# A change to a kernel

A Trainium2 kernel in raw Bass. Each change is traced through the code before it is run; then its result is given, and at the end why.

## The inputs

From the reference program:

~~~python
D_MODEL = 1024
BATCH = 1
SEQ = 1024
DEPTH = 2
CHUNK = 64
Q_BLOCK = 128
F32 = jnp.float32
HEAD_DIM = 64
N_HEADS_SB = 8
N_HEADS_FOX = 8
FORGET_BIAS = 3.0
N_HEADS_DSA = 16
DSA_LATENT = 192
DSA_ROPE = 64
DSA_KEY_DIM = DSA_ROPE + DSA_LATENT
DSA_V_HEAD = 64
IDX_HEADS = 16
IDX_DIM = 64
IDX_TOPK = 256
IDX_SCALE = (IDX_HEADS * IDX_DIM) ** -0.5
ROPE_THETA = 500000.0
D_FF = 2816
CONV_WIDTH = 3
LN_EPS = 1e-5
ALPHA = (2 * DEPTH) ** 0.25
BETA = (8 * DEPTH) ** -0.25
W_IN_AB = 3 * (N_HEADS_SB + N_HEADS_FOX) * HEAD_DIM + N_HEADS_FOX
W_IN_C = N_HEADS_DSA * DSA_KEY_DIM + DSA_ROPE + DSA_LATENT + IDX_HEADS * IDX_DIM + IDX_DIM + IDX_HEADS
kernel_name = 'hybrid_stickbreak_fox_dsa_convffn'
_drawn_inputs = setup_inputs
def setup_inputs(seed: int = 0) -> dict:
    key = jax.random.key(seed)
    ks = jax.random.split(key, 32)
    nrm = lambda k, shape, scale: jax.random.normal(k, shape, F32) * scale
    offsets = jax.random.randint(ks[1], (BATCH, 1), 0, 4096, dtype=jnp.int32)
    positions = (offsets + jnp.arange(SEQ, dtype=jnp.int32)[None, :]).astype(jnp.int32)
    inp = {'x': nrm(ks[0], (BATCH, SEQ, D_MODEL), 1.0), 'positions': positions}
    d_in = D_MODEL ** -0.5
    inp['l0_w_in'] = nrm(ks[2], (D_MODEL, W_IN_AB), d_in)
    inp['l0_b_f'] = FORGET_BIAS + nrm(ks[3], (N_HEADS_FOX,), 0.1)
    inp['l0_w_o'] = nrm(ks[4], (D_MODEL, D_MODEL), d_in * BETA)
    inp['l0_ln1_g'] = 1.0 + nrm(ks[5], (D_MODEL,), 0.02)
    inp['l0_ln1_b'] = nrm(ks[6], (D_MODEL,), 0.02)
    inp['l0_w_up'] = nrm(ks[7], (D_MODEL, 2 * D_FF), d_in)
    inp['l0_conv_w'] = nrm(ks[8], (CONV_WIDTH, D_FF), CONV_WIDTH ** -0.5)
    inp['l0_conv_b'] = nrm(ks[9], (D_FF,), 0.02)
    inp['l0_w_down'] = nrm(ks[10], (D_FF, D_MODEL), D_FF ** -0.5 * BETA)
    inp['l0_ln2_g'] = 1.0 + nrm(ks[11], (D_MODEL,), 0.02)
    inp['l0_ln2_b'] = nrm(ks[12], (D_MODEL,), 0.02)
    inp['l1_w_in'] = nrm(ks[13], (D_MODEL, W_IN_C), d_in)
    inp['l1_w_uv'] = nrm(ks[14], (N_HEADS_DSA, DSA_LATENT, DSA_V_HEAD), DSA_LATENT ** -0.5)
    inp['l1_w_o'] = nrm(ks[15], (N_HEADS_DSA * DSA_V_HEAD, D_MODEL), (N_HEADS_DSA * DSA_V_HEAD) ** -0.5 * BETA)
    inp['l1_ln1_g'] = 1.0 + nrm(ks[16], (D_MODEL,), 0.02)
    inp['l1_ln1_b'] = nrm(ks[17], (D_MODEL,), 0.02)
    inp['l1_w_up'] = nrm(ks[18], (D_MODEL, 2 * D_FF), d_in)
    inp['l1_conv_w'] = nrm(ks[19], (CONV_WIDTH, D_FF), CONV_WIDTH ** -0.5)
    inp['l1_conv_b'] = nrm(ks[20], (D_FF,), 0.02)
    inp['l1_w_down'] = nrm(ks[21], (D_FF, D_MODEL), D_FF ** -0.5 * BETA)
    inp['l1_ln2_g'] = 1.0 + nrm(ks[22], (D_MODEL,), 0.02)
    inp['l1_ln2_b'] = nrm(ks[23], (D_MODEL,), 0.02)
    return inp
def setup_inputs(seed=0):
    import zlib
    import numpy as np
    out = dict(_drawn_inputs(seed))
    spreads = {}
    factors = {'l0_b_f': 64.0,
     'l0_conv_b': 8.0,
     'l0_ln2_g': 2.688,
     'l1_ln1_g': 2.785,
     'l1_ln1_b': 2.782,
     'l1_conv_b': 8.0,
     'l1_ln2_g': 7.971,
     'l1_ln2_b': 8.211}
    for name, (base, spread) in spreads.items():
        noise = np.random.default_rng([zlib.crc32(name.encode()), seed]).standard_normal(out[name].shape)
        drawn = base * np.exp(spread * noise) if base else spread * noise
        out[name] = __import__('jax').numpy.asarray(drawn.astype(out[name].dtype))
    for name, factor in factors.items():
        out[name] = (out[name] * factor).astype(out[name].dtype)
    return out
~~~

## The kernel

This version passes the check below. Parts that the changes do not touch are left out, as marked.

~~~python
import numpy as np
from contextlib import ExitStack
import concourse.bass as bass
from concourse import mybir
F32 = mybir.dt.float32
BF16 = mybir.dt.bfloat16
I32 = mybir.dt.int32
ALU = mybir.AluOpType
ACT = mybir.ActivationFunctionType
AX = mybir.AxisListType
P = 128
D_MODEL = 1024
SEQ = 1024
DEPTH = 2
KT = D_MODEL // P
TB = SEQ // P
HALF = SEQ // 2
CHUNK = 64
HEAD_DIM = 64
N_SB = 8
N_FOX = 8
N_PAIRS = (N_SB + N_FOX) // 2
# ... lines 23 to 29 left out
IDX_SCALE = float(IDX_HEADS * IDX_DIM) ** -0.5
SB_SCALE = float(HEAD_DIM) ** -0.5
# ... lines 32 to 40 left out
SLOTS = 4
LATE_BLOCKS = list(range(TB // 2, TB))
EARLY_BLOCKS = list(range(TB // 2))
# ... lines 44 to 50 stand in the diff
def batches_through(t):
    return sum(2 if query_block(s) >= 4 else 1 for s in range(t + 1))
BATCHES = batches_through(STEPS - 1)
def since(first, n):
    return first + max(n, 0)
def before(pair, step, back):
    return (pair, step - back) if step >= back else (pair - 1, step - back + STEPS)
def trailing(pair, slot, kind, prev, lag, after_turn=None):
    def behind(k):
        return lag if after_turn is None else TURN_LAG[k] + after_turn
    if kind and slot >= behind(kind):
        return kind, pair, slot - behind(kind)
    if prev and slot < behind(prev):
        return prev, pair - 1, slot - behind(prev) + STEPS
    return None, 0, 0
def wait_if(eng, semaphore, value):
    if not isinstance(value, int) or value > 0:
        eng.wait_ge(semaphore, value)
# ... lines 69 to 73 left out
class Feed:
    def __init__(self, uses, used, dram, pieces, iters, counted=True):
        self.dram, self.pieces, self.iters = dram, pieces, iters
        self.base, self.used_base = dict(uses), dict(used)
        self.order, self.per_iter = [], {s: 0 for s in range(SLOTS)}
        for slot, _ in pieces:
            self.order.append(self.per_iter[slot])
            self.per_iter[slot] += 1
        for s in range(SLOTS):
            uses[s] += iters * self.per_iter[s]
            if counted:
                used[s] += iters * self.per_iter[s]
# ... lines 86 to 88 left out
        slot = self.slot(n)
        return self.base[slot] + i * self.per_iter[slot] + self.order[n]
    def used(self, n, i):
        slot = self.slot(n)
        return self.used_base[slot] + i * self.per_iter[slot] + self.order[n]
def program(nc, t_in, out):
    with ExitStack() as ctx:
        start = (nc.sbuf_base + 63) // 64 * 64
        KB = 1024
        limit = nc.sbuf_usable_end - start
        def sb(name, shape, dt, at):
            size = int(np.prod(shape[1:])) * (2 if dt == BF16 else 4)
            assert at + size <= limit, (name, at + size, limit)
            return nc.alloc_sbuf_tensor_at(name, shape, dt, offset=start + at)
        class Room:
            def __init__(self, at):
                self.at = at
# ... lines 106 to 110 left out
        def sem(name):
            layer_sems.append(nc.alloc_semaphore(name))
            return layer_sems[-1]
# ... lines 114 to 118 left out
        ident = keep("ident", [P, P], F32)
        ident_b = keep("ident_b", [P, P], BF16)
# ... lines 121 to 128 left out
        row_inv = keep("row_inv", [P, 4], F32)
        tiny = keep("tiny", [P, 8], F32)
        ones = keep("ones", [P, 1], F32)
# ... lines 132 to 136 left out
        xt_hi = wroom("xt_hi", [P, KT, SEQ], BF16)
        xt_lo = wroom("xt_lo", [P, KT, SEQ], BF16)
# ... lines 139 to 142 left out
        def banks(b):
            return ps[:, b:b + 2, :].rearrange("p a n -> p (a n)")
        w_loaded = [sem(f"w_loaded{s}") for s in range(SLOTS)]
        w_cast = [sem(f"w_cast{s}") for s in range(SLOTS)]
        w_split = [sem(f"w_split{s}") for s in range(SLOTS)]
        w_used = [sem(f"w_used{s}") for s in range(SLOTS)]
# ... lines 149 to 151 left out
        feed_qkv = Feed(uses, used, lambda n, i: t_in["l0_qkv"][3 * i + n], [(0, 1024), (1, 1024), (2, 1024)],
                        N_PAIRS, counted=False)
# ... lines 154 to 159 left out
        feed_o0 = row_tiles("l0_o", KT)
# ... lines 161 to 168 left out
        feed_o1 = row_tiles("l1_o", KT)
        feed_up1 = strips("l1_up", 4, FT // 2)
        feed_down1 = row_tiles("l1_down", FT)
        def load_piece(sp, feed, n, i):
            slot, cols = feed.pieces[n]
            sp.wait_ge(w_split[slot], feed.use(n, i))
            sp.dma_start(w_stage[slot][:, 0:cols], feed.dram(n, i)).then_inc(w_loaded[slot], 16)
# ... lines 176 to 187 left out
        def split_piece(pool, feed, n, i):
            slot, cols = feed.pieces[n]
            pool.wait_ge(w_loaded[slot], 16 * (feed.use(n, i) + 1))
            pool.wait_ge(w_used[slot], feed.used(n, i))
            pool.tensor_tensor(w_hi[slot][:, 0:cols], w_stage[slot][:, 0:cols], ones[:, 0:1].to_broadcast([P, cols]),
                               ALU.mult).then_inc(w_cast[slot], 1)
            pool.wait_ge(w_cast[slot], feed.use(n, i) + 1)
            pool.tensor_tensor(w_lo[slot][:, 0:cols], w_stage[slot][:, 0:cols], w_hi[slot][:, 0:cols],
                               ALU.subtract).then_inc(w_split[slot], 1)
        def split_first(pool, feed, ns=range(SLOTS)):
# ... lines 198 to 208 left out
        def products(pe, feed, n, i, bank, act_hi, act_lo, k0, k1, first, last):
            slot = feed.slot(n)
            pe.wait_ge(w_split[slot], feed.use(n, i) + 1)
            for k in range(k0, k1):
                wh = w_hi[slot][:, (k - k0) * P:(k - k0 + 1) * P]
                wl = w_lo[slot][:, (k - k0) * P:(k - k0 + 1) * P]
                for m, (w, a) in enumerate(((wh, act_hi), (wh, act_lo), (wl, act_hi))):
# ... lines 216 to 220 left out
        def row_product(pe, feed, n, bank, act_hi, act_lo, b, k, tiles):
            slot = feed.slot(n)
            rows = slice(b * P, (b + 1) * P)
            for m, (a, w) in enumerate(((act_hi, w_hi), (act_hi, w_lo), (act_lo, w_hi))):
                for h in range(2):
# ... lines 226 to 234 stand in the diff
                    pe.wait_ge(*banks_read)
                if j == 0:
                    pe.wait_ge(w_split[feed.slot(n)], feed.use(n, 0) + 1)
                row_product(pe, feed, n, 2 * j, act_hi, act_lo, LATE_BLOCKS[j], n, KT)
        def product_part(pe, feed, n, h, ks):
            slot, bank = feed.slot(n), 2 * n
            for k in ks:
                wh, wl = w_hi[slot][:, k * P:(k + 1) * P], w_lo[slot][:, k * P:(k + 1) * P]
                for m, (w, a) in enumerate(((wh, xt_hi), (wh, xt_lo), (wl, xt_hi))):
# ... lines 244 to 270 left out
        room = Room(arena)
# ... lines 272 to 277 left out
        low = Room(res_at)
# ... lines 279 to 307 left out
        def start_scalar(act):
# ... lines 309 to 312 left out
            for k in range(KT):
                act.wait_ge(s_xt[k], 16)
                act.activation(xt_hi[:, k, :], xt_f[:, k, :], ACT.Copy).then_inc(s_xh, 1)
# ... lines 316 to 318 left out
            act.activation(gate_x[:, :], banks(0)[0:8, :], ACT.Identity, bias=gate_b[:, 0:1]).then_inc(s_gact, 1)
# ... lines 320 to 322 left out
            act.activation(gate_a[:, :], gate_a[:, :], ACT.Exp, scale=-1.0).then_inc(s_gact, 1)
            act.wait_ge(s_gact, 3)
            act.activation(gate_a[:, :], gate_a[:, :], ACT.Ln, bias=1.0).then_inc(s_gact, 1)
        def start_gpsimd(pool):
# ... lines 327 to 354 left out
            pool.tensor_tensor(wf_lo[:, :, :], wf_f[:, :, :], wf_hi[:, :, :], ALU.subtract).then_inc(s_wfl, 1)
# ... lines 356 to 367 left out
        def start_vector(dve):
            for k in range(KT):
                dve.wait_ge(s_xh, k + 1)
                dve.tensor_tensor(xt_lo[:, k, :], xt_f[:, k, :], xt_hi[:, k, :], ALU.subtract).then_inc(s_xl, 1)
# ... lines 372 to 381 left out
            gthen(dve.tensor_tensor_scan(gate_c[:, :], gate_m[:, :], gate_a[:, :], 0.0, ALU.add, ALU.subtract))
            dve.wait_ge(s_const, 6)
            for r in range(3):
                gthen(dve.tensor_copy(gate_p[:, :], gate_c[:, :]))
                gthen(dve.tensor_copy(cum_rows[32 * r:32 * r + 8, :], gate_p[:, :]))
                if r < 2:
# ... lines 388 to 404 stand in the diff
        v_hi, v_lo, nv_hi, nv_lo = [room(n, [P, TB, P], BF16) for n in ("v_hi", "v_lo", "nv_hi", "nv_lo")]
        scratch = Room(room.at)
        pos_i = scratch("pos_i", [P, SEQ], I32)
        pos_f, angle, turns, rope_c, rope_s = [scratch(n, [P, SEQ], F32) for n in
            ("pos_f", "angle", "turns", "rope_c", "rope_s")]
        pt_hi = [room("pt_hi0", [P, TB, 512], BF16), room("pt_hi1", [P, TB // 2, 512], BF16)]
# ... lines 411 to 420 stand in the diff
        s_cur, s_curv, s_pick = sem("qk_current"), sem("v_current"), sem("pick_current")
        half_slots = [(0, 1), (2, 3, 4), (5, 6, 7), (8, 9), (10, 11, 12), (13, 14, 15)]
# ... lines 423 to 448 left out
        def proj_slot(pe, slot, pair):
            for e, slots in enumerate(half_slots):
                if slot in slots:
                    at, of = slots.index(slot), len(slots)
# ... lines 453 to 457 left out
        def proj_dst(e, pair):
            if e < 4:
                hi, lo = ((nq_hi, nq_lo), (nk_hi, nk_lo))[e // 2]
                cols = slice(e % 2 * HALF, (e % 2 + 1) * HALF)
# ... lines 462 to 465 left out
        def proj_evac_hi(act, e, pair):
            hi, _, src = proj_dst(e, pair)
# ... lines 468 to 472 left out
            act.activation(hi, src, ACT.Copy).then_inc(s_pjh, 1)
        def proj_evac_lo(dve, e, pair):
            hi, lo, src = proj_dst(e, pair)
            dve.wait_ge(s_pjh, 6 * pair + e + 1)
            dve.tensor_tensor(lo, src, hi, ALU.subtract).then_inc(s_pjl, 1)
        def make_current_qk(dve, hh, pair):
# ... lines 479 to 481 left out
            other = slice((1 - hh) * HEAD_DIM, (2 - hh) * HEAD_DIM)
            for dst, to, src in ((q_both[hh], rows, nq_hi), (q_both[hh], other, nq_lo), (k_twice[hh], rows, nk_hi),
                                 (k_twice[hh], other, nk_hi), (k_lo, rows, nk_lo)):
                dve.tensor_copy(dst[to, :], src[rows, :]).then_inc(s_cur, 1)
        def make_current_v(dve, hh, pair):
            wait_if(dve, s_pv, 4 * (pair - 1) + 2 * (hh + 1))
            dve.wait_ge(s_pjl, 6 * pair + 6)
            cols = slice(hh * HEAD_DIM, (hh + 1) * HEAD_DIM)
            for dst, src in ((v_hi, nv_hi), (v_lo, nv_lo)):
                dve.tensor_copy(dst[:, :, cols], src[:, :, cols]).then_inc(s_curv, 1)
        def batch_list(t):
            i, at = query_block(t), batches_through(t) - (2 if query_block(t) >= 4 else 1)
            if i < 4:
                return [(at, 0, i + 1)]
            return [(at, 0, 4), (at + 1, 4, i - 3)]
# ... lines 497 to 520 stand in the diff
                src = ps[:, 5 + n % 2, 0:m * P].rearrange("p (b n) -> p b n", b=m)
                return self.pt_hi[g][:, j0:j0 + m, qs:qs + P], self.pt_lo[g][:, j0:j0 + m, qs:qs + P], src
            def write_hi(self, act, pair, t):
                for n, j0, m in batch_list(t):
                    hi, _, src = self.views(t, n, j0, m)
                    if t % 4 == 0 and j0 == 0:
                        wait_if(act, self.group_done, 4 * pair + t // 4 - 1)
                    act.wait_ge(self.made, BATCHES * pair + n + 1)
                    act.activation(hi, src, ACT.Copy).then_inc(self.hi, 1)
            def write_lo(self, dve, pair, t):
                for n, j0, m in batch_list(t):
                    hi, lo, src = self.views(t, n, j0, m)
                    dve.wait_ge(self.hi, BATCHES * pair + n + 1)
                    dve.tensor_tensor(lo, src, hi, ALU.subtract).then_inc(self.lo, 1)
# ... lines 535 to 543 stand in the diff
            k, p, t = trailing(pair, slot, kind, prev, None, after_turn)
            if not k or group_end(t) is None:
                return None
            return p, 2 * (t // 8) + group_end(t)
        def pair_tensor(pe, pair, kind, prev, project):
            for slot in slots_of(kind, prev, 5):
                if kind:
                    t, i, hh = slot, query_block(slot), slot // 8
                    n = (i + 1) * P
                    rows = slice(hh * HEAD_DIM, (hh + 1) * HEAD_DIM)
                    if t % 8 == 0:
                        pe.wait_ge(s_cur, 10 * pair + 5 * (hh + 1))
                        if kind == "fox":
                            pe.wait_ge(s_pick, 2 * (pair - N_SB // 2) + hh + 1)
                    wait_if(pe, s_sfree, STEPS * pair + t - 1)
                    for c in range(0, n, 512):
# ... lines 560 to 563 left out
                        parts = [(q_both[hh][:, qs], k_twice[hh][:, c:c + w]),
# ... lines 565 to 576 left out
                for part, cuts in enumerate((((0, 3), (0, 1)), ((3, TB), (1, TB // 2)))):
# ... lines 578 to 582 left out
                    if g == 0 and part == 0:
                        pe.wait_ge(s_curv, 4 * p + 2 * (hh + 1))
                    if part == 0:
                        pe.wait_ge(turning.lo, BATCHES * p + batches_through(4 * group + 3))
                        wait_if(pe, s_ol, 4 * p + group)
                    for j in range(*cuts[g]):
                        qs = max(0, j - 4) * P if g == 0 else j * P
                        ends = j == (TB, TB // 2)[g] - 1
                        for m, (v, pt) in enumerate(((v_hi, pt_hi), (v_lo, pt_hi), (v_hi, pt_lo))):
                            mm = pe.matmul(ps[hh * 64:hh * 64 + 64, 7, qs:512], v[:, j, hh * 64:hh * 64 + 64],
                                           pt[g][:, j, qs:512], start=(j == 0 and m == 0),
                                           stop=(ends and m == 2), skip_group_check=True)
# ... lines 595 to 615 stand in the diff
                    proj_evac_hi(act, e, p)
                turned, p, at = trailing(pair, slot, kind, prev, None, 1)
                if turned:
                    if prev is None and at == 0:
                        act.wait_ge(s_tabst, 64)
                    turning.write_hi(act, p, at)
                found = group_in(slot, 4, pair, kind, prev)
                if found:
                    p, group = found
                    hi, _, src = mix_views(group, p)
# ... lines 626 to 664 stand in the diff
                t, n = slot, (query_block(slot) + 1) * P
                for e, p in proj_ends(slot, pair, project, prev is None) if kind else ():
                    proj_evac_lo(dve, e, p)
                turned, p, at = trailing(pair, slot, kind, prev, None, 1)
                if turned:
                    turning.write_lo(dve, p, at)
                found = group_in(slot, 4, pair, kind, prev)
                if found:
                    p, group = found
                    hi, lo, src = mix_views(group, p)
                    dve.wait_ge(s_oh, 4 * p + group + 1)
# ... lines 676 to 689 stand in the diff
                                      ALU.max).then_inc(s_mx, 1)
                    dve.wait_ge(s_mx, STEPS * own + t + 1)
                    dve.tensor_scalar(neg_max[:, t % 4:t % 4 + 1], row_max[:, t % 4:t % 4 + 1], -SB_SCALE, None,
                                      ALU.mult).then_inc(s_nm, 1)
# ... lines 694 to 712 stand in the diff
                    elif slot == 1:
                        make_current_v(dve, 0, pair)
# ... lines 715 to 718 left out
        def split_qkv_hi(pool, n, pair):
            pool.wait_ge(w_loaded[n], 16 * (feed_qkv.use(n, pair) + 1))
            pool.wait_ge(s_pj, 6 * (pair - 1) + 2 * (n + 1))
            pool.tensor_tensor(w_hi[n][:, :], w_stage[n][:, :], ones[:, 0:1].to_broadcast([P, KT * P]),
                               ALU.mult).then_inc(w_cast[n], 1)
        def split_qkv_lo(pool, n, pair):
            pool.wait_ge(w_cast[n], feed_qkv.use(n, pair) + 1)
            pool.tensor_tensor(w_lo[n][:, :], w_stage[n][:, :], w_hi[n][:, :], ALU.subtract).then_inc(w_split[n], 1)
# ... lines 727 to 735 stand in the diff
                    split_qkv_lo(pool, 2, pair + 1)
                elif t in (6, 11):
# ... lines 738 to 740 left out
        def pick_head(pool, pair, hh):
            if not isinstance(pair, int) or pair > N_SB // 2:
                pool.wait_ge(s_qk, STEPS * (pair - 1) + 8 * (hh + 1))
            pool.tensor_copy(pick_now[:, hh:hh + 1, :],
                             cum_pick[:, bass.ds(2 * (pair - N_SB // 2) + hh, 1), :]).then_inc(s_pick, 1)
        def all_pairs(eng, each):
            first_fox = N_SB // 2
            each(eng, 0, "sb", None, True)
# ... lines 749 to 770 left out
        def rotary_sines(act, t):
# ... lines 772 to 775 left out
            act.activation(rope_c[:, :], angle[:, :], ACT.Sin, scale=0.5).then_inc(s_sin, 1)
        def rotary_finish(dve, t):
            dve.wait_ge(s_sin, 2 * t + 2)
            dve.tensor_tensor(rope_c[:, :], rope_c[:, :], rope_c[:, :], ALU.mult).then_inc(s_tab, 1)
            dve.wait_ge(s_tab, 11 * t + 9)
            dve.tensor_scalar(rope_c[:, :], rope_c[:, :], -2.0, 1.0, ALU.mult, ALU.add).then_inc(s_tab, 1)
            dve.tensor_scalar(rope_s[:, :], rope_s[:, :], rope_rows[:, 2 * t + 1:2 * t + 2], None,
                              ALU.mult).then_inc(s_tab, 1)
        def rotary_store(act, t):
            act.wait_ge(s_tab, 11 * t + 11)
            for c, tab in enumerate((rope_c, rope_s)):
                act.dma_start(tables[2 * t + c], tab[:, :]).then_inc(s_tabst, 16)
        def heads_sync(sp):
            load_rest(sp, feed_qkv)
            load_first(sp, feed_o0)
            sp.wait_ge(s_tabst, 64)
        def heads_gpsimd(pool):
            for n in range(2):
                split_qkv_hi(pool, n, 1)
# ... lines 795 to 800 stand in the diff
                split_qkv_hi(pool, 2, pair + 1)
                split_qkv_lo(pool, 2, pair + 1)
# ... lines 803 to 806 left out
            split_qkv_hi(pool, 2, N_PAIRS - 1)
            split_qkv_lo(pool, 2, N_PAIRS - 1)
            for hh in range(2):
                pick_head(pool, N_PAIRS - 1, hh)
            split_first(pool, feed_o0, (3,))
            pool.wait_ge(s_pj, 6 * N_PAIRS)
            split_first(pool, feed_o0, (0, 1, 2))
# ... lines 814 to 820 left out
        def heads_scalar(act):
            rotary_sines(act, 0)
            rotary_store(act, 0)
# ... lines 824 to 830 stand in the diff
            all_pairs(act, pair_scalar)
        def heads_vector(dve):
# ... lines 833 to 840 left out
            rotary_finish(dve, 1)
            proj_evac_lo(dve, 4, 0)
# ... lines 843 to 848 stand in the diff
        def back_and_norm(tag, feed, tiles, act_hi, act_lo, names, free_at, bank_of, next_feed, early, load_x=None,
                          final=None, after=None, started=None):
# ... lines 851 to 874 left out
            def turned_views(i):
                lo_bank, hi_bank = turn_banks(i)
                cols = slice(BLOCKS[i] * P, (BLOCKS[i] + 1) * P)
# ... lines 878 to 908 left out
            def tensor_program(pe):
# ... lines 910 to 928 left out
                def turn(i):
                    pe.wait_ge(s_b, i + 1)
                    if i == 0:
                        pe.wait_ge(s_acc, GROUP + 1)
                    elif i == 2:
                        pe.wait_ge(s_acc, GROUP + 2)
                    elif i == GROUP + 1:
                        pe.wait_ge(s_acc, 2 * GROUP)
                    freed = {1: 1, 2: 0, 3: 2, 4: 4, 5: 0, 6: 5, 7: 6}.get(i, 0)
                    if freed:
                        pe.wait_ge(s_nl, 2 * freed)
                    for k in range(KT):
                        mm = pe.transpose(ps[:, turn_banks(i)[k // 4], k % 4 * P:(k % 4 + 1) * P],
                                          x_res[:, BLOCKS[i], k * P:(k + 1) * P], ident[:, :])
                    mm.then_inc(s_nt, 1)
# ... lines 944 to 963 left out
                def unit(n, h, ks):
# ... lines 965 to 1066 left out
        def early_strips(feed):
            def unit(pe, n, h, ks):
# ... lines 1069 to 1169 left out
        room = Room(arena)
# ... lines 1171 to 1252 left out
        def index_scalar(act):
# ... lines 1254 to 1272 left out
            for h in range(2):
                src = ps[:, h, 0:320].rearrange("p (b n) -> p b n", b=4)
                act.activation(w_idx[:, 4 * h:4 * h + 4, :], src[:, :, 64:80], ACT.Copy,
                               scale=IDX_SCALE).then_inc(s_w5, 1)
# ... lines 1277 to 1353 left out
        room = Room(after_score)
# ... lines 1355 to 1442 left out
        def topk_vector(dve):
# ... lines 1444 to 1456 left out
            for i in range(TB):
                cell = hide[:, at_of[i]:at_of[i] + span[i]]
                if i in picky:
                    dve.tensor_scalar(cell, score[:, sc_at[i]:sc_at[i] + span[i]], -2e38, MASKED, ALU.is_gt,
                                      ALU.mult).then_inc(s_hide, 1)
# ... lines 1462 to 1468 left out
        room = Room(arena + 8 * KB + 2 * TB * LATENT * 2 + (sum(span) * 2 + 31) // 32 * 32)
# ... lines 1470 to 1500 left out
        def move_parts(eng, pair, t, far):
# ... lines 1502 to 1508 left out
            dst = pt7[g][:, :, j0:j0 + m, qs:qs + P]
            src = turned_bank(n)[:, :, 0:m * P].rearrange("p a (b n) -> p a b n", b=m)
            if far:
                eng.tensor_copy(dst, src).then_inc(s_far, 1)
            else:
                eng.activation(dst, src, ACT.Copy).then_inc(s_near, 1)
# ... lines 1515 to 1517 left out
        s_up, s_uph, s_upl = sem("up_projected"), sem("up_hi_written"), sem("up_lo_written")
        def up_views(group, pair):
            hh, g = group // 2, group % 2
            rows, cols = slice(hh * 64, hh * 64 + 64), slice((1 - g) * 512, (1 - g) * 512 + 512)
# ... lines 1522 to 1524 left out
        def latent_tensor(pe, pair, kind, prev):
            for slot in slots_of(kind, prev, 7):
# ... lines 1527 to 1542 left out
                for part, cuts in enumerate((((0, 2), (0, 1)), ((2, 4), (1, 2)), ((4, TB), (2, TB // 2)))):
# ... lines 1544 to 1553 left out
                    low_cols, high_cols, both = slice(0, P), slice(P, LATENT), slice(P, LATENT + 64)
                    for ct, parts in enumerate((((val_hi, low_cols, 0), (val_hi, low_cols, 1),
                                                 (val_lo, low_cols, 0)),
                                                ((val_hi, both, 0), (val_hi, high_cols, 1)))):
                        _, _, dst = context_views(ct)
                        if part == 0 and ct == 1:
                            wait_if(pe, s_upl, 4 * p + group)
                        for j in range(*cuts[g]):
                            qs = max(0, j - 4) * P if g == 0 else j * P
                            ends = j == (TB, TB // 2)[g] - 1
                            for m, (v, cols, hi_or_lo) in enumerate(parts):
                                mm = pe.matmul(dst[0:cols.stop - cols.start, qs:512], v[:, j, cols],
                                               pt7[g][:, hi_or_lo, j, qs:512], start=(j == 0 and m == 0),
                                               stop=(ends and m == len(parts) - 1), skip_group_check=True)
# ... lines 1568 to 1574 stand in the diff
                    turn_parts(pe, p, t)
                found = group_in(slot, 5, pair, kind, prev)
                if found:
# ... lines 1578 to 1581 left out
                    _, _, dst = up_views(group, p)
                    for ct in range(2):
                        uh, ul = uvn_hi[:, ct, group // 2, :], uvn_lo[:, ct, group // 2, :]
                        xh, xl = ctx_hi[:, ct, :], ctx_lo[:, ct, :]
                        for m, (a, b) in enumerate(((uh, xh), (uh, xl), (ul, xh))):
                            mm = pe.matmul(dst, a, b, start=(ct == 0 and m == 0), stop=(ct == 1 and m == 2))
                    mm.then_inc(s_up, 1)
        def latent_scalar(act, pair, kind, prev):
            for slot in slots_of(kind, prev, 7):
                turned, p, at = trailing(pair, slot, kind, prev, None, 1)
# ... lines 1592 to 1596 left out
                if found:
                    p, group = found
                    hi, _, src = up_views(group, p)
                    act.wait_ge(s_up, 4 * p + group + 1)
                    act.activation(hi, src, ACT.Copy).then_inc(s_uph, 1)
                found = group_in(slot, 5, pair, kind, prev)
                if found:
# ... lines 1604 to 1606 left out
                    for ct in range(2):
                        hi, _, src = context_views(ct)
                        act.activation(hi, src, ACT.Copy).then_inc(t_ch, 1)
                two_back, p, t = trailing(pair, slot, kind, prev, 2)
                if two_back:
# ... lines 1612 to 1614 left out
                    act.activation(parts7[t % 4][0][:, 0:n], prob7[t % 4][:, 0:n], ACT.Copy,
                                   scale=row_inv[:, t % 4:t % 4 + 1]).then_inc(t_ph, 1)
                if kind:
                    t, n = slot, span[query_block(slot)]
                    act.wait_ge(t_nm, STEPS * pair + t + 1)
                    act.activation(prob7[t % 4][:, 0:n], prob7[t % 4][:, 0:n], ACT.Exp, scale=DSA_SCALE,
                                   bias=neg_max[:, t % 4:t % 4 + 1],
                                   accum_out=row_sum[:, t % 4:t % 4 + 1]).then_inc(t_ex, 1)
        def latent_vector(dve, pair, kind, prev):
            for slot in slots_of(kind, prev, 7):
                turned, p, at = trailing(pair, slot, kind, prev, None, 1)
# ... lines 1626 to 1630 left out
                if found:
                    p, group = found
                    hi, lo, src = up_views(group, p)
                    dve.wait_ge(s_uph, 4 * p + group + 1)
                    dve.tensor_tensor(lo, src, hi, ALU.subtract).then_inc(s_upl, 1)
                found = group_in(slot, 5, pair, kind, prev)
                if found:
                    p, group = found
                    for ct in range(2):
                        hi, lo, src = context_views(ct)
                        dve.wait_ge(t_ch, 2 * (4 * p + group) + ct + 1)
                        dve.tensor_tensor(lo, src, hi, ALU.subtract).then_inc(t_cl, 1)
                if kind:
# ... lines 1644 to 1650 left out
                    dve.tensor_scalar(neg_max[:, t % 4:t % 4 + 1], row_max[:, t % 4:t % 4 + 1], -DSA_SCALE,
                                      None, ALU.mult).then_inc(t_nm, 1)
                one_back, p, t = trailing(pair, slot, kind, prev, 1)
                if one_back:
                    n = span[query_block(t)]
                    dve.wait_ge(t_ex, STEPS * p + t + 1)
                    dve.reciprocal(row_inv[:, t % 4:t % 4 + 1], row_sum[:, t % 4:t % 4 + 1]).then_inc(t_ri, 1)
                two_back, p, t = trailing(pair, slot, kind, prev, 2)
                if two_back:
                    n = span[query_block(t)]
                    dve.wait_ge(t_ph, STEPS * p + t + 1)
                    dve.scalar_tensor_tensor(parts7[t % 4][1][:, 0:n], prob7[t % 4][:, 0:n],
                                             row_inv[:, t % 4:t % 4 + 1], parts7[t % 4][0][:, 0:n],
                                             ALU.mult, ALU.subtract).then_inc(t_w, 1)
# ... lines 1665 to 1681 left out
        def attend_gpsimd(pool):
            flat = "p a h n -> p (a h n)"
            whole, hi, lo = [u[:, :, :, :].rearrange(flat) for u in (uv_f, uv_hi, uv_lo)]
            pool.wait_ge(s_uvl, 16)
            pool.tensor_tensor(hi, whole, ones[:, 0:1].to_broadcast([P, 2 * N_DSA * 64]),
                               ALU.mult).then_inc(s_uvh, 1)
            pool.wait_ge(s_uvh, 1)
            pool.tensor_tensor(lo, whole, hi, ALU.subtract).then_inc(s_uvs, 1)
# ... lines 1690 to 1717 left out
def tiles(w, cols=P):
# ... lines 1719 to 1788 left out
~~~

## The check

Each version is built for the chip and then run in the instruction-level simulator with its race detector on. The run must end, and the outputs must be finite and agree with the reference within bounds. A version can fail by a data race, a semaphore race, a deadlock, NaN or inf, wrong values, a read of memory that it has not written, or a refusal by the build. The simulator fills memory that was never written with NaN and refuses most reads of bytes that still belong to an earlier tile.

## Change 1, to the kernel above

~~~diff
--- before.py
+++ after.py
@@ -44,7 +44,7 @@
 BLOCKS = LATE_BLOCKS + EARLY_BLOCKS
 GROUP = TB // 2
 STEPS = 16
-TURN_LAG = {"sb": 3, "fox": 4, "latent": 4}
+TURN_LAG = {"sb": 3, "fox": 3, "latent": 4}
 assert SEQ % P == 0 and D_FF % P == 0 and N_DSA == 2 * N_PAIRS
 def query_block(t):
     return TB - 1 - t % TB
@@ -226,9 +226,11 @@
                     mm = pe.matmul(ps[:, bank + h, :], a[:, k, rows], w[slot][:, h * HALF:(h + 1) * HALF],
                                    start=(k == 0 and m == 0), stop=(k == tiles - 1 and m == 2))
             return mm
-        def opening_product(pe, slot, first_slot, feed, act_hi, act_lo, tiles_ready, banks_read):
-            unit = slot - first_slot
-            if 0 <= unit < 2 * SLOTS:
+        def opening_product(pe, slot, slots, feed, act_hi, act_lo, tiles_ready, banks_read):
+            if slot not in slots:
+                return
+            at, count = slots.index(slot), len(slots)
+            for unit in range(2 * SLOTS * at // count, 2 * SLOTS * (at + 1) // count):
                 n, j = unit // 2, unit % 2
                 if unit == 0:
                     pe.wait_ge(*tiles_ready)
@@ -388,17 +390,15 @@
                     gthen(dve.tensor_tensor(gate_c[:, :], gate_c[:, :], gate_p[:, :], ALU.subtract))
         low = Room(res_at + 4 * KB)
         pick_now = low("pick_now", [96, 2, P], BF16)
-        z_at = [low.at, low.at + 4 * KB]
-        score_z = [low(f"score_z{b}", [P, SEQ], F32) for b in range(2)]
-        soft_a = [low(f"soft_a{b}", [P, SEQ], F32) for b in range(2)]
+        take = [low(f"take{b}", [P, SEQ], F32) for b in range(2)]
+        stay = [low(f"stay{b}", [P, SEQ], F32) for b in range(2)]
         prob = [low(f"prob{b}", [P, SEQ], F32) for b in range(2)]
         assert low.at <= arena
         room = Room(arena)
         mix_hi = room("mix_hi", [P, KT, SEQ], BF16)
         mix_lo = room("mix_lo", [P, KT, SEQ], BF16)
         prob += [room(f"prob{b}", [P, SEQ], F32) for b in range(2, 4)]
-        z_at += [room.at, room.at + 4 * KB]
-        score_z += [room(f"score_z{b}", [P, SEQ], F32) for b in range(2, 4)]
+        take += [room(f"take{b}", [P, SEQ], F32) for b in range(2, 4)]
         q_both, k_twice = [[room(f"{n}{hh}", [P, SEQ], BF16) for hh in range(2)] for n in ("q_both", "k_twice")]
         k_lo = room("k_lo", [P, SEQ], BF16)
         nq_hi, nq_lo, nk_hi, nk_lo = [room(n, [P, SEQ], BF16) for n in ("nq_hi", "nq_lo", "nk_hi", "nk_lo")]
@@ -411,10 +411,8 @@
         pt_lo = [room("pt_lo0", [P, TB, 512], BF16), room("pt_lo1", [P, TB // 2, 512], BF16)]
         s_qk = sem("scores_ready")
         s_sfree = sem("score_bank_read")
-        s_r, s_ab, s_e, s_ln, s_sc, s_sub = [sem(n) for n in
-            ("relu_ready", "abs_ready", "exp_ready", "log1p_ready", "suffix_ready", "exponent_ready")]
+        s_stay, s_sc, s_edge = [sem(n) for n in ("stay_ready", "suffix_ready", "edge_set")]
         s_mx, s_nm, s_ri = sem("max_ready"), sem("neg_max_ready"), sem("inverse_ready")
-        s_ph = sem("prob_hi_written")
         s_wsb, s_wfox = sem("sb_weights_ready"), sem("fox_weights_ready")
         s_pv, s_oh, s_ol = sem("pv_ready"), sem("mix_hi_written"), sem("mix_lo_written")
         s_pj, s_pjh, s_pjl = sem("projected"), sem("proj_hi_written"), sem("proj_lo_written")
@@ -497,24 +495,20 @@
         def group_end(t):
             return t % 8 // 4 if t % 4 == 3 else None
         class Turning:
-            def __init__(self, tag, prob, parts, pt_hi, pt_lo, group_done):
-                self.prob, self.parts = prob, parts
-                self.pt_hi, self.pt_lo, self.group_done = pt_hi, pt_lo, group_done
+            def __init__(self, tag, prob, pt_hi, pt_lo, group_done):
+                self.prob, self.group_done = prob, group_done
+                self.pt_hi, self.pt_lo = pt_hi, pt_lo
                 self.made = sem(f"{tag}_turned")
                 self.hi = sem(f"{tag}_turned_hi")
                 self.lo = sem(f"{tag}_turned_lo")
                 assert BATCHES % 2 == 0
-            def turn(self, pe, pair, t, weights, ready, in_parts):
+            def turn(self, pe, pair, t, weights, ready):
                 pe.wait_ge(weights, ready)
                 for n, j0, m in batch_list(t):
                     wait_if(pe, self.lo, BATCHES * pair + n - 1)
                     for j in range(m):
                         dst, cols = ps[:, 5 + n % 2, j * P:(j + 1) * P], slice((j0 + j) * P, (j0 + j + 1) * P)
-                        if in_parts:
-                            for a, part in enumerate(self.parts[t % 4]):
-                                mm = pe.matmul(dst, part[:, cols], ident_b[:, :], start=(a == 0), stop=(a == 1))
-                        else:
-                            mm = pe.transpose(dst, self.prob[t % 4][:, cols], ident[:, :])
+                        mm = pe.transpose(dst, self.prob[t % 4][:, cols], ident[:, :])
                     mm.then_inc(self.made, 1)
             def views(self, t, n, j0, m):
                 g, qs = t % 8 // 4, query_block(t) % 4 * P
@@ -535,9 +529,7 @@
             def prob_free(self, pair, t):
                 p, last = before(pair, t, 4)
                 return BATCHES * p + batches_through(last)
-        parts0 = [[sb(f"prob_{n}{b}", [P, SEQ], BF16, z_at[b] + 2 * KB * a) for a, n in enumerate(("hi", "lo"))]
-                  for b in range(4)]
-        turning = Turning("att0", prob, parts0, pt_hi, pt_lo, s_pv)
+        turning = Turning("att0", prob, pt_hi, pt_lo, s_pv)
         def slots_of(kind, prev, last):
             return range(STEPS if kind else TURN_LAG[prev] + last)
         def group_in(slot, after_turn, pair, kind, prev):
@@ -595,21 +587,22 @@
                     if part == 1:
                         mm.then_inc(s_pv, 1)
                 if not kind:
-                    opening_product(pe, slot, 1, feed_o0, mix_hi, mix_lo, (s_ol, 4 * (N_PAIRS - 1)),
+                    opening_product(pe, slot, range(1, 8), feed_o0, mix_hi, mix_lo, (s_ol, 4 * (N_PAIRS - 1)),
                                     (s_sfree, STEPS * N_PAIRS))
                 kind_then, p, t = trailing(pair, slot, kind, prev, None, 0)
                 if prev is None and kind_then and t == 0:
                     pe.wait_ge(s_pjl, 6)
                 if kind_then == "sb":
-                    turning.turn(pe, p, t, s_wsb, STEPS * p + t + 1, False)
+                    turning.turn(pe, p, t, s_wsb, STEPS * p + t + 1)
                 elif kind_then == "fox":
-                    turning.turn(pe, p, t, s_wfox, STEPS * (p - N_SB // 2) + t + 1, True)
+                    turning.turn(pe, p, t, s_wfox, STEPS * (p - N_SB // 2) + t + 1)
         def mix_views(group, pair):
             hh, g = group // 2, group % 2
             rows, cols = slice(hh * 64, hh * 64 + 64), slice((1 - g) * 512, (1 - g) * 512 + 512)
             return mix_hi[rows, pair, cols], mix_lo[rows, pair, cols], ps[rows, 7, :]
         def pair_scalar(act, pair, kind, prev, project):
-            own = pair - N_SB // 2
+            if kind == "fox" and prev == "sb":
+                act.preload_act_table_set("natural_log_exp_and_others")
             for slot in slots_of(kind, prev, 5):
                 t, n = slot, (query_block(slot) + 1) * P
                 for e, p in proj_ends(slot, pair, project, prev is None) if kind else ():
@@ -626,39 +619,24 @@
                     act.wait_ge(s_pv, 4 * p + group + 1)
                     act.activation(hi, src, ACT.Copy).then_inc(s_oh, 1)
                 if kind == "sb":
+                    scores = banks(2 * (t % 2))[:, 0:n]
                     act.wait_ge(s_qk, STEPS * pair + t + 1)
-                    wait_if(act, s_sub, STEPS * pair + t - 3)
-                    act.activation(score_z[t % 4][:, 0:n], banks(2 * (t % 2))[:, 0:n], ACT.Copy,
-                                   scale=SB_SCALE).then_inc(s_sfree, 1)
+                    wait_if(act, s_sc, STEPS * pair + t - 1)
+                    act.activation(stay[t % 2][:, 0:n], scores, ACT.Sigmoid, scale=-SB_SCALE).then_inc(s_stay, 1)
+                    wait_if(act, s_wsb, STEPS * pair + t - 3)
+                    act.activation(take[t % 4][:, 0:n], scores, ACT.Sigmoid, scale=SB_SCALE).then_inc(s_sfree, 1)
                 two_back, p2, t2 = trailing(pair, slot, kind, prev, 2)
                 n2 = (query_block(t2) + 1) * P
                 if two_back == "fox":
+                    w = prob[t2 % 4][:, 0:n2]
                     act.wait_ge(s_ri, STEPS * (p2 - N_SB // 2) + t2 + 1)
-                    wait_if(act, turning.made, turning.prob_free(p2, t2))
-                    act.activation(parts0[t2 % 4][0][:, 0:n2], prob[t2 % 4][:, 0:n2], ACT.Copy,
-                                   scale=row_inv[:, t2 % 4:t2 % 4 + 1]).then_inc(s_ph, 1)
+                    act.activation(w, w, ACT.Copy, scale=row_inv[:, t2 % 4:t2 % 4 + 1]).then_inc(s_wfox, 1)
                 if kind == "fox":
                     act.wait_ge(s_nm, STEPS * (pair - N_SB // 2) + t + 1)
-                    if t < 4 and prev == "sb":
-                        act.wait_ge(turning.made, turning.prob_free(pair, t))
-                    else:
-                        p4, t4 = before(own, t, 4)
-                        act.wait_ge(s_wfox, STEPS * p4 + t4 + 1)
+                    act.wait_ge(turning.made, turning.prob_free(pair, t))
                     act.activation(prob[t % 4][:, 0:n], banks(2 * (t % 2))[:, 0:n], ACT.Exp, scale=SB_SCALE,
                                    bias=neg_max[:, t % 4:t % 4 + 1],
                                    accum_out=row_sum[:, t % 4:t % 4 + 1]).then_inc(s_sfree, 1)
-                one_back, p1, t1 = trailing(pair, slot, kind, prev, 1)
-                soft = soft_a[t1 % 2][:, 0:(query_block(t1) + 1) * P]
-                if one_back == "sb":
-                    act.wait_ge(s_ab, STEPS * p1 + t1 + 1)
-                    act.activation(soft, soft, ACT.Exp, scale=-1.0).then_inc(s_e, 1)
-                if one_back == "sb":
-                    act.wait_ge(s_e, STEPS * p1 + t1 + 1)
-                    act.activation(soft, soft, ACT.Ln, bias=1.0).then_inc(s_ln, 1)
-                if two_back == "sb":
-                    w = prob[t2 % 4][:, 0:n2]
-                    act.wait_ge(s_sub, STEPS * p2 + t2 + 1)
-                    act.activation(w, w, ACT.Exp).then_inc(s_wsb, 1)
         def pair_vector(dve, pair, kind, prev, project):
             own = pair - N_SB // 2
             for slot in slots_of(kind, prev, 5):
@@ -676,14 +654,6 @@
                     dve.tensor_tensor(lo, src, hi, ALU.subtract).then_inc(s_ol, 1)
                 kind1, p1, t1 = trailing(pair, slot, kind, prev, 1)
                 n1 = (query_block(t1) + 1) * P
-                if kind == "sb":
-                    z = score_z[t % 4][:, 0:n]
-                    dve.wait_ge(s_sfree, STEPS * pair + t + 1)
-                    wait_if(dve, s_sc, STEPS * pair + t - 1)
-                    dve.scalar_tensor_tensor(soft_a[t % 2][:, 0:n], z, -1.0, z, ALU.mult,
-                                             ALU.max).then_inc(s_ab, 1)
-                    wait_if(dve, turning.made, turning.prob_free(pair, t))
-                    dve.tensor_scalar(prob[t % 4][:, 0:n], z, 0.0, None, ALU.max).then_inc(s_r, 1)
                 if kind == "fox":
                     dve.wait_ge(s_qk, STEPS * pair + t + 1)
                     dve.tensor_reduce(row_max[:, t % 4:t % 4 + 1], banks(2 * (t % 2))[:, 0:n], AX.X,
@@ -694,19 +664,12 @@
                 if kind1 == "fox":
                     dve.wait_ge(s_sfree, STEPS * p1 + t1 + 1)
                     dve.reciprocal(row_inv[:, t1 % 4:t1 % 4 + 1], row_sum[:, t1 % 4:t1 % 4 + 1]).then_inc(s_ri, 1)
-                two_back, p2, t2 = trailing(pair, slot, kind, prev, 2)
-                n2 = (query_block(t2) + 1) * P
-                if two_back == "fox":
-                    dve.wait_ge(s_ph, STEPS * (p2 - N_SB // 2) + t2 + 1)
-                    dve.scalar_tensor_tensor(parts0[t2 % 4][1][:, 0:n2], prob[t2 % 4][:, 0:n2],
-                                             row_inv[:, t2 % 4:t2 % 4 + 1], parts0[t2 % 4][0][:, 0:n2],
-                                             ALU.mult, ALU.subtract).then_inc(s_wfox, 1)
                 if kind1 == "sb":
-                    dve.wait_ge(s_r, STEPS * p1 + t1 + 1)
-                    dve.wait_ge(s_ln, STEPS * p1 + t1 + 1)
-                    back = slice(n1 - 1, None, -1)
-                    dve.tensor_tensor_scan(prob[t1 % 4][:, back], prob[t1 % 4][:, back], soft_a[t1 % 2][:, back],
-                                           0.0, ALU.add, ALU.add).then_inc(s_sc, 1)
+                    dve.wait_ge(s_stay, STEPS * p1 + t1 + 1)
+                    wait_if(dve, turning.made, turning.prob_free(p1, t1))
+                    dve.tensor_tensor_scan(prob[t1 % 4][:, n1 - 2::-1], stay[t1 % 2][:, n1 - 1:0:-1],
+                                           ones[:, 0:1].to_broadcast([P, n1 - 1]), 1.0, ALU.mult,
+                                           ALU.mult).then_inc(s_sc, 1)
                 if kind and prev:
                     if slot == 0:
                         make_current_qk(dve, 1, pair)
@@ -727,9 +690,10 @@
         def pair_gpsimd_sb(pool, pair):
             for t in range(STEPS):
                 n = (query_block(t) + 1) * P
+                pool.wait_ge(s_sfree, STEPS * pair + t + 1)
                 pool.wait_ge(s_sc, STEPS * pair + t + 1)
-                pool.tensor_tensor(prob[t % 4][:, 0:n], score_z[t % 4][:, 0:n], prob[t % 4][:, 0:n],
-                                   ALU.subtract).then_inc(s_sub, 1)
+                pool.tensor_tensor(prob[t % 4][:, 0:n], take[t % 4][:, 0:n], prob[t % 4][:, 0:n],
+                                   ALU.mult).then_inc(s_wsb, 1)
                 if t == 2:
                     split_qkv_hi(pool, 2, pair + 1)
                 elif t == 3:
@@ -795,6 +759,7 @@
                 split_qkv_lo(pool, n, 1)
             for hh in range(2):
                 pick_head(pool, N_SB // 2, hh)
+            pool.wait_ge(s_edge, 4)
             with pool.Fori(0, N_SB // 2) as pair:
                 pair_gpsimd_sb(pool, pair)
             with pool.Fori(N_SB // 2, N_PAIRS - 2) as pair:
@@ -824,7 +789,7 @@
             proj_evac_hi(act, 0, 0)
             proj_evac_hi(act, 1, 0)
             rotary_sines(act, 1)
-            act.preload_act_table_set("natural_log_exp_and_others")
+            act.preload_act_table_set("sigmoid_and_others")
             for e in range(2, 6):
                 proj_evac_hi(act, e, 0)
             rotary_store(act, 1)
@@ -843,6 +808,9 @@
             proj_evac_lo(dve, 5, 0)
             for hh in range(2):
                 make_current_v(dve, hh, 0)
+            for b in range(4):
+                dve.memset(prob[b][:, P - 1:SEQ:P], 0.0).then_inc(s_edge, 1)
+            dve.wait_ge(s_edge, 4)
             all_pairs(dve, pair_vector)
         opening = phase(start_sync, start_gpsimd, start_tensor, start_scalar, start_vector)
         heads = phase(heads_sync, heads_gpsimd, heads_tensor, heads_scalar, heads_vector)
@@ -1568,7 +1536,7 @@
                     if part == 2:
                         mm.then_inc(t_pv, 1)
                 if not kind:
-                    opening_product(pe, slot, 2, feed_o1, xt_hi, xt_lo, (s_upl, 4 * (N_PAIRS - 1)),
+                    opening_product(pe, slot, range(2, 10), feed_o1, xt_hi, xt_lo, (s_upl, 4 * (N_PAIRS - 1)),
                                     (t_mx, STEPS * N_PAIRS))
                 turned, p, t = trailing(pair, slot, kind, prev, None, 0)
                 if turned:
~~~

### Trace

1. The hunks in order.
- `TURN_LAG["fox"]` goes 4 to 3.
- `opening_product` takes a range of slots and may issue several units in one.
- In SBUF, `score_z` becomes `take[0..3]`, `soft_a` becomes `stay[0..1]`, and `z_at` and `parts0` go.
- Semaphores `s_r, s_ab, s_e, s_ln, s_sub, s_ph` go; `s_stay` and `s_edge` come.
- `Turning.turn` always transposes fp32 `prob` into banks 5 and 6.
- `pair_scalar`: two Sigmoids for sb, an in-place scale for fox, a table preload.
- `pair_vector`: a multiplicative scan over n-1 columns; the sb preparation and the fox residue go.
- `pair_gpsimd_sb`: multiply instead of subtract, incrementing `s_wsb`.
- `heads_*`: edge memsets, an `s_edge` wait, a sigmoid preload.
- Latent call: `range(2, 10)`.

2. Layout. Each renamed tile is `[P, SEQ]` F32 in the same place: two, two, two in `low`, then two `prob` and two `take` in `room`. No address moves and no total grows. `parts0` only aliased the old scores, and every printed use of it is removed. Uses in left-out lines cannot be judged.

3. The mathematics. The old weight was exp(z_j minus the sum of softplus over k>=j), which equals sigmoid(z_j) times the product over k>j of sigmoid(-z_k). The new scan has state 1.0, data0 `stay[:, n1 - 1:0:-1]` and output `prob[:, n1-2::-1]`. For n1=1024 the first output is column 1022 = stay[1023], the last is column 0 = the product of stay[1..1023]. Both views hold 1023 elements, as does the broadcast. For n1=128 each holds 127. The gate scan (`ADD`, `SUBTRACT`) shows the same form of state op0 data0, then op1 data1. Multiplying by `ones` changes nothing.

4. Column n-1 is not written by the scan, yet GpSimd reads `prob[:, 0:n]`. Is it written? The memset covers columns 127, 255, ..., 1023 in all four buffers. Steps 0..3 read 1023, 895, 767, 639 from buffers 0..3, all among them. Step 4 reads column 511 of buffer 0, which step 0's product wrote with a finite value. Step 8 reads 1023 again, likewise finite. So no unwritten read and no NaN.

5. Is the value right there? The true factor is 1, while the buffer holds 0 or a stale weight. It matters only if `take[:, n-1]` is nonzero. That column is the last key of the diagonal block, visible to row 127 only if the mask lets a query see itself. With a strict mask, take is sigmoid of a large negative number, 0, and the product is 0. The mask's lines are left out. Stick-breaking conventionally uses keys before the query, and choosing 0.0 for the edge is consistent with it. This remains the main residual doubt.

6. sb synchronisation, step t. `stay[t % 2]` was read by scan t-2: `wait_if(act, s_sc, STEPS * pair + t - 1)` counts scans 0..t-2. `take[t % 4]` was read by product t-4: `s_wsb` at t-3 covers it. At pair 0, t=4 these are 3 and 1; in pair 1, t=0, they are 15 and 13, meaning steps 14 and 12 of pair 0. Correct.

7. Score bank. Stay reads the bank first, take second, and only take increments `s_sfree`. PE reuses the bank after `STEPS * pair + t - 1`, i.e. take of t-2. The Trainium skill's PSUM page says the ScalarE queue is strict FIFO, so the earlier read has ended when the later one completes. DVE does not read it during sb, so no two readers meet there.

8. Buffer `prob[t % 4]`. Scan t waits `turning.made` for t-4; that transpose waited `s_wsb` for t-4. For pair 0, t=0: before gives step 12 of pair -1, -24+21=-3, skipped. The memsets are ordered before the scan by `dve.wait_ge(s_edge, 4)` and before Pool by its own wait. Product t waits `s_sfree` t+1 and `s_sc` t+1, so both inputs are complete. Its read of its own old column n-1 is ordered through made, then `s_sc`. PE turns at `s_wsb` t+1, incremented only by Pool.

9. Can sb stall? ACT slot 10 needs product 6, hence scan 6 in DVE slot 7, hence made 2 in PE slot 5. Stay(10) needs scan 8, DVE slot 9, hence stay 8 and made 4 (PE slot 7). DVE slot 9 also writes lo for step 5, whose hi is in ACT slot 9. All of these lie in slots before ACT slot 10. Pool's split waits sit at the same t as before. No cycle.

10. sb to fox. At fox t=0, ACT waits made for sb step 12: 24p+21, given by PE in slot 15 of the previous pair. At t=3 it needs step 15, turned in PE slot 2; its scan is in DVE slot 0 (`kind1 == "sb"`) and its product is the last of Pool's loop. No sb Sigmoid trails into this pair, so the table preload at its start strands none.

11. Fox steady state. Exp t waits made(t-4); the scale of t-2 waits `s_ri`, which followed `s_sfree`, then writes `prob` in place and increments `s_wfox`; PE turns t-3. At t=10: turn 6 is in PE slot 9, its scale in ACT slot 8; its banks need lo of step 5, whose hi is in ACT slot 9. No cycle. `row_sum` and `row_inv` t-4 are free through made(t-4), after `s_wfox`, after `s_ri`. Is `neg_max` overwritten early? DVE waits `s_qk` t, and PE had waited `s_sfree` for t-2, so exp t-4 is done.

12. Lag 3 at the end: `slots_of` gives 3+5=8 slots, 0..7. `group_in(slot, 4)` reaches t=15 at slot 7-1=6, inside. `write_hi` reaches 15 at slot 3. Equal lags leave no gap between kinds.

13. `opening_product` over range(1, 8): 8*at//7 gives units 0,1,2,3,4,5 in slots 1..6 and units 6 and 7 in slot 7. All eight run once, in order. Unit 0 retains the tile wait (`s_ol` 28) and the `s_sfree` 128 wait. range(2, 10) yields one unit per slot, as before.

14. Operands. Pool touches only SBUF. The scan has two SBUF inputs starting at partition 0. `ones` was already in use by Pool splits. The fp32 transpose with `ident` is the former sb path. Sigmoid tables: the ScalarE page names sigmoid_and_others and says Copy is in every set, so the evacuations work; fox returns to the exp set. Underflow of the long product gives 0, harmless, and the 40 ULP sigmoid budget is no looser than exp's 400.

15. Weighing. No printed wait is short, no cycle appears, and each byte read has a writer. The riskiest new access is Pool's read of column n-1, closed against NaN by `dve.memset(prob[b][:, P - 1:SEQ:P], 0.0)`; its value rests on the unseen strict mask. The forecast is a pass, with wrong values as the next possibility.

Verdict before the run: it passes the check (chance of passing: 83 in 100).

### Result

The version passed the check. It also gave the right result on a Trainium2 chip.

## Why change 1 passed

A near version failed with a data race:

~~~text
RaceCondition: Single-core race (core 0)
WRITE(prob0_95) without proper synchronization with prior op WRITE(prob0_95) which is DVE instruction #61, but this WRITE is only synchronized with DVE instructions through #56.
Prior Instruction I-8181 : DVE Memset out=[dt.float32@prob0_95_set+127:[[1024, 128], [128, 8]]] mode=Const constant=0  update:S[edge_set]++1
[cut]
~~~

From that version to this one:

~~~diff
--- before.py
+++ after.py
@@ -811,4 +811,5 @@
             for b in range(4):
                 dve.memset(prob[b][:, P - 1:SEQ:P], 0.0).then_inc(s_edge, 1)
+            dve.wait_ge(s_edge, 4)
             all_pairs(dve, pair_vector)
         opening = phase(start_sync, start_gpsimd, start_tensor, start_scalar, start_vector)
~~~

The place that could most easily break is the first scan into each of the four `prob` buffers. `dve.memset(prob[b][:, P - 1:SEQ:P], 0.0)` writes columns 127, 255, ..., 1023. The scan at t = 0 writes columns 1022 down to 0 of `prob[0]`, so seven of those eight columns are written twice by the same engine. For the first four steps `turning.made` gives no help: at t = 0 the wait value is -24 + 21 = -3, and `wait_if` skips it. At t = 0 the wait on `s_stay` orders ScalarE, not the memsets.

In this version `dve.wait_ge(s_edge, 4)` stands between the memsets and `all_pairs(dve, pair_vector)`, so all four have completed before any scan. Pool has its own `pool.wait_ge(s_edge, 4)` ahead of its read of column n-1.

The near version lacks only the DVE wait. Its message names the memset, "DVE instruction #61", as the prior write, and says the later write is synchronized "only ... through #56". It does not name the later instruction; the t = 0 scan is the likely one. The rule comes from the message: program order on DVE does not order two overlapping writes. The Vector page states it for a read after a write, and no measurement there covers write after write.

The trace in hindsight. The forecast was right. Step 8 decided it: it found the `turning.made` wait skipped at -3 and named `dve.wait_ge(s_edge, 4)` as what orders the memsets before the scan. Step 15 ranked Pool's read of column n-1 as riskiest, whereas the near version's run shows the overlap of memset and a DVE write.

Step 11 is false where it says turn 6's "banks need lo of step 5, whose hi is in ACT slot 9". Turn 6 is batch 10 and waits for `24p + 9`, batches 0 to 8, which ends at step 4; its hi is in ACT slot 8. The conclusion of no cycle stands.

Step 5 rested on the left-out mask; the simulator's check agreed, and the chip gave the right result.

To carry over. When a change adds an initialising write that a later instruction of the same Vector queue partly overwrites, check for a semaphore wait between them, above all on first trips where the ring wait is skipped.
